# A change to a kernel

A Trainium2 kernel in raw Bass. Each change is traced through the code before it is run; then its result is given, and at the end why.

## The inputs

From the reference program:

~~~python
D_MODEL = 1024
BATCH = 1
SEQ = 512
DEPTH = 1
N_ATTN_HEADS = 8
HEAD_DIM = 64
ATTN_WIDTH = N_ATTN_HEADS * HEAD_DIM
N_CONV_GROUPS = 8
CONV_GROUP_DIM = 64
CONV_WIDTH = N_CONV_GROUPS * CONV_GROUP_DIM
CONV_KSIZE = 3
D_FF = 2816
Q_BLOCK = 128
N_SUBLAYERS = 3
N_MOD = 3
EPS = 1e-6
FFN_RES_WEIGHT = 0.5
MIX_IN_WIDTH = 3 * CONV_WIDTH + 3 * ATTN_WIDTH + 2 * D_MODEL
CHUNK = 64
PLE_DIM = 256
GMLP_GROUPS = 8
GMLP_GROUP_DIM = 128
GMLP_WIDTH = GMLP_GROUPS * GMLP_GROUP_DIM
GMLP_BLOCK = 128
FOX_HEADS = 16
FOX_HEAD_DIM = 64
FOX_WIDTH = FOX_HEADS * FOX_HEAD_DIM
CONV_WIDTH_2 = 3
N_BRANCH = 2
IN_COLS = 2 * GMLP_WIDTH + 3 * FOX_WIDTH + FOX_HEADS + N_BRANCH * D_MODEL
_drawn_inputs = setup_inputs
def setup_inputs(seed=0):
    out = dict(first_inputs(seed))
    for name, value in second_inputs(seed + 1).items():
        if name != "x":
            out[name + "_2"] = value
    return out
def setup_inputs(seed=0):
    import zlib
    import numpy as np
    out = dict(_drawn_inputs(seed))
    spreads = {}
    factors = {'norm1_g': 8.0,
     'norm2_g': 6.278,
     'b_merge': 8.0,
     'norm3_g': 45.82,
     'norm_mix_g_2': 4.313,
     'gmlp_ln_g_2': 8.0,
     'gmlp_ln_b_2': 8.0,
     'norm_ffn_g_2': 12.215,
     'conv_b_2': 12.459,
     'norm_ple_g_2': 200.0,
     'norm_final_g_2': 22.534,
     'gmlp_b_s_2': 3.014,
     'p_2': 8.0,
     'w_ple_2': 8.0,
     'w_ple_gate_2': 8.0}
    for name, (base, spread) in spreads.items():
        noise = np.random.default_rng([zlib.crc32(name.encode()), seed]).standard_normal(out[name].shape)
        drawn = base * np.exp(spread * noise) if base else spread * noise
        out[name] = __import__('jax').numpy.asarray(drawn.astype(out[name].dtype))
    for name, factor in factors.items():
        out[name] = (out[name] * factor).astype(out[name].dtype)
    return out
~~~

## The kernel

This version passes the check below. Parts that the changes do not touch are left out, as marked.

~~~python
from contextlib import ExitStack
import concourse.bass as bass
from concourse import mybir
F32 = mybir.dt.float32
F32R = mybir.dt.float32r
ACT = mybir.ActivationFunctionType
ALU = mybir.AluOpType
AX_X = mybir.AxisListType.X
P = 128
S = 512
D = 1024
DT = D // P
DFF = 2816
FT = DFF // P
ST = S // P
# ... lines 16 to 21 left out
RING = 4
LEAD = 3
SLOT = 8 * P
FFN_PARTS = [(0, 12, (6, 6)), (12, 10, (5, 5))]
Q_OFF = {3: 0, 2: 512, 0: 896, 1: 1024}
K_OFF = {0: 0, 1: 512, 3: 896, 2: 1024}
PACK = 1280
T_PARTS = [((0,), 0, 512), ((1, 3), 512, 512), ((2,), 1024, 256)]
B_DENSE, B_O = 0, 7
B_HEAD = (1, 4)
B_V, B_VT, B_FT = 1, 4, 2
# ... lines 33 to 49 left out
def build(nc, a, out):
# ... lines 51 to 53 left out
    with ctx:
        base_addr = 16512
        cursor = [base_addr]
        def place(name, shape, dt, offset=None):
            size = 4
            for x in shape[1:]:
                size *= x
            at = cursor[0] if offset is None else offset
            if offset is None:
                cursor[0] += (size + 31) // 32 * 32
            t = nc.alloc_sbuf_tensor_at(name, shape, dt, offset=at)
            return t
        def sem(name):
            return ctx.enter_context(nc.semaphore(name))
# ... lines 68 to 73 left out
        ident = place("ident", [P, P], F32)
# ... lines 75 to 79 left out
        cols = place("cols", [P, 3 * P], F32)
        mods = place("mods", [P, 72], F32)
        gains = place("gains", [P, 40], F32)
        cact = place("cact", [P, DT], F32)
        one_col = place("one_col", [P, 1], F32)
        small = place("small", [P, 40], F32)
        eps_col = place("eps_col", [P, 1], F32)
        eps2_col = place("eps2_col", [P, 1], F32)
        tmp = place("tmp", [P, 2 * S], F32)
        sq = place("sq", [P, 2 * S], F32)
        ssq = place("ssq", [P, S], F32)
        late = cursor[0]
        rt = place("rt", [P, S], F32)
        inv = place("inv", [P, S], F32)
        region = cursor[0]
        end = 229344
        row = 4 * S
        def rows(n):
            return region + n * row
        xtok = place("xtok", [P, ST * D], F32, base_addr + 4 * DT * S)
        vrow = place("vrow", [P, 3 * P], F32, base_addr + 8 * DT * S)
        wada = place("wada", [P, DT * 2 * D], F32, rows(0))
        ada_at = end - 8 * row
# ... lines 103 to 108 stand in the diff
        al = place("al", [P, 12 * S], F32R, rows(12))
        prod = place("prod", [P, 2 * S], F32, rows(24))
        assert rows(32) <= ada_at
        def attention_tiles(tag, at, at_pr):
# ... lines 113 to 176 left out
        ps = ctx.enter_context(nc.psum_tensor("ps", [P, 8 * S], F32))
        def bank(b, c0=0, w=S, p0=0, p1=P):
            return ps[p0:p1, b * S + c0:b * S + c0 + w]
# ... lines 180 to 188 left out
        C_BADA, C_N1, C_N2, C_N3, C_BM, C_C = 0, 72, 80, 88, 96, 112
        C_CW0, C_CW1, C_NMIX, C_NFFN, C_NPLE, C_FIN = P, P + 44, P + 88, P + 96, P + 104, P + 112
        C_CW2, C_CB, C_KW = 2 * P, 2 * P + 44, 2 * P + 88
        VROWS = (120, 120, 100)
        GN_MIX, GN_ROOT = 24, 32
        M_NM, M_RS, M_RI, M_G0, M_G2 = 0, 8, 16, 24, 32
        raw_ld = [sem(f"raw_ld{r}") for r in range(RING)]
        slots_taken = sem("slots_taken")
        w_hi = sem("w_hi")
        w_lo = sem("w_lo")
        chunk_done = sem("chunk_done")
        h_new = sem("h_new")
        sq_done = sem("sq_done")
        ssq_add = sem("ssq_add")
        ms_done = sem("ms_done")
        rms_done = sem("rms_done")
        inv_done = sem("inv_done")
        norm_t = sem("norm_t")
# ... lines 207 to 219 stand in the diff
        mods_done = sem("mods_done")
        derived = sem("derived")
        def stage_sems(tag, names):
            return {n: sem(tag + "_" + n) for n in names.split()}
        F = stage_sems("ffn", "pre step gate prod hi lo res")
        ORDER = {"ffn1": 0, "ffn2": 1, "ffn3": 2, "merge1": 0, "merge2": 1}
        A = {"att1": stage_sems("att1", "q_hi q_lo k_hi k_lo vt v_tr v_hi v_lo f s s_free p t t_hi t_lo av o_x o_s o_hi o_lo e ln c"),
# ... lines 227 to 233 stand in the diff
        zeroed = sem("zeroed")
        sq2_done, ssq2_add, root_inv = sem("sq2_done"), sem("ssq2_add"), sem("root_inv")
        scaled = sem("scaled")
        SCALED = {"att2": 0, "ffn3": 4}
        out_done = sem("out_done")
# ... lines 239 to 241 left out
        N_VECS, N_SETUP = 18, 11
        vscr = place("vscr", [P, 3 * P], F32, base_addr + 12 * DT * S - 6 * P * 4)
        sneg, cneg, ones_f = (vscr[:, x * P:(x + 1) * P] for x in range(3))
        gmask = place("gmask", [P, P], F32, rows(13) + 1536)
        def ahead(n, *sems):
# ... lines 247 to 254 stand in the diff
                    A["att1"]["o_s"], A["att2"]["o_s"], A["att1"]["o_lo"], A["att2"]["o_lo"], A["att1"]["s_free"], A["att2"]["p"], A["att2"]["f_tok"],
                    G["v_lo"], G["a_lo"])
        block = ctx.enter_context(nc.Block())
        @block.sync
        def _(sp):
            def load(c, it, src):
                r, kt = c % RING, src.shape[1]
                dst = raw[:, r * SLOT:r * SLOT + kt * P].rearrange("p (k n) -> p k n", n=P)
                sp.wait_ge(w_lo, c + 1 + it)
                sp.sem_inc(slots_taken, 1)
                sp.dma_start(dst, src).then_inc(raw_ld[r], 16)
# ... lines 266 to 276 left out
            def load_attention(name, pairs, w, q0, k0, v0, f0):
                nb = AT_[name]
                with sp.Fori(0, pairs) as p:
                    for n, col in enumerate((q0, k0, v0, f0)):
                        load(nb + n, 4 * p, weight(w, 0, DT, p * P + col))
            def load_merge(name, w_gates, ga0, w_a, w_b):
                nb = AT_[name]
                with sp.Fori(0, DT) as m:
                    load(nb, 4 * m, weight(w_gates, 0, DT, m * P + ga0))
                    load(nb + 1, 4 * m, weight(w_gates, 0, DT, m * P + (ga0 + D)))
                    load(nb + 2, 4 * m, weight(w_a, 0, w_a.shape[0] // P, m * P))
                    load(nb + 3, 4 * m, weight(w_b, 0, w_b.shape[0] // P, m * P))
            def load_square(name, w, col0=0):
                nb = AT_[name]
# ... lines 291 to 298 stand in the diff
                 a["b_merge"][0, 0], a["b_merge"][0, 1], a["c"][0]),
                (a["conv_w_2"][0, 0], a["conv_w_2"][0, 1], a["norm_mix_g_2"][0], a["norm_ffn_g_2"][0],
                 a["norm_ple_g_2"][0], a["final_g"]),
                (a["conv_w_2"][0, 2], a["conv_b_2"][0], a["conv_w"][0, 0], a["conv_w"][0, 1], a["conv_w"][0, 2]),
            )):
                r = 0
                for v in parts:
                    k = v.shape[0] // P
                    sp.dma_start(vrow[r:r + k, t * P:(t + 1) * P], v.rearrange("(r c) -> r c", c=P)).then_inc(vec_ld, 16)
                    r += k
# ... lines 309 to 314 stand in the diff
            wm = a["w_mix_in"][0]
            load_attention("att1", 4, wm, 3 * AW, 4 * AW, 5 * AW, 0)
            nb = AT_["conv1"]
            with sp.Fori(0, AT // 2) as i:
# ... lines 319 to 324 left out
            load(AT_["fgate"], 0, weight(wi, 0, DT, 5 * D))
            load_attention("att2", 8, wi, 2 * D, 3 * D, 4 * D, D)
            nb = AT_["zu"]
            with sp.Fori(0, DT // 4) as i:
# ... lines 329 to 343 left out
        def _(pe):
# ... lines 345 to 348 left out
            def dense(c, it, b, kt, xh, xl, k0=0, first=True, last=True, ready=None):
                r = c % RING
                pe.wait_ge(w_lo, RING + c + 1 + it)
                for k in range(kt):
# ... lines 353 to 356 left out
                    mm = mm3(bank(b), wh[:, w], wl[:, w], xh[:, x], xl[:, x], first and k == 0, last and k == kt - 1)
                mm.then_inc(chunk_done, 1)
            def dense_pair(c, banks, kt, xh, xl, ready, middle=None):
                pe.wait_ge(w_lo, RING + c + 2)
                for k in range(kt):
                    pe.wait_ge(ready[0], ready[1] + k + 1)
                    x = slice(k * S, (k + 1) * S)
                    for n, b in enumerate(banks):
                        r = (c + n) % RING
                        w = slice(r * SLOT + k * P, r * SLOT + (k + 1) * P)
                        mm = mm3(bank(b), wh[:, w], wl[:, w], xh[:, x], xl[:, x], k == 0, k == kt - 1)
# ... lines 368 to 373 left out
            def mean_square(q):
                pe.wait_ge(ssq_add, 9 * q + 10)
                pe.matmul(bank(B_O), mean_w[:, :], ssq[:, :], start=True, stop=True).then_inc(ms_done, 1)
# ... lines 377 to 381 left out
            def ffn(f, conv):
                s_, q, n0, r0 = F, RES_ROUND[f], FT * ORDER[f], DT * ORDER[f]
                for part, ((j0, tiles, kts), (gb, db)) in enumerate(zip(FFN_PARTS, chunks[f])):
# ... lines 385 to 397 left out
                    if f == "ffn1" and part == 0:
                        ada_reduce((2,))
                    if part == 1:
                        pe.wait_ge(s_["res"], 2 + r0 + DT)
                    with pe.Fori(0, DT // 2) as i:
                        for mm in range(2):
                            if part == 0:
                                pe.wait_ge(s_["res"], r0 + mm + 1 + 2 * i)
                            else:
                                pe.wait_ge(h_new, 8 * q + mm + 1 + 2 * i)
                            for x in range(2):
                                k0 = x * kts[0]
# ... lines 410 to 419 stand in the diff
                                      one_col[:, :], start=True, stop=True, skip_group_check=True)
                x.then_inc(ada_red, 1)
            def scores(t, A_, g, hh, kind):
                for i in (3, 2, 0, 1):
                    w = (i + 1) * P
                    dst = bank(B_HEAD[hh], Q_OFF[i], w)
                    q = slice(hh * S + i * P, hh * S + (i + 1) * P)
                    c = slice(hh * S, hh * S + w)
                    pe.matmul(dst, t["qa"][:, q], t["ka"][:, c], start=True, stop=False, skip_group_check=True)
                    pe.matmul(dst, t["qb"][:, q], t["ka" if kind == 1 else "kb"][:, c], start=False, stop=False, skip_group_check=True)
                    mask = neg_strict if kind == 1 else neg_causal
                    mm = pe.matmul(bank(B_HEAD[hh], Q_OFF[i] + i * P, P), ident_r[:, :], mask[:, :], start=False, stop=True,
                                   skip_group_check=True)
                mm.then_inc(A_["s"], 1)
            def turn_probs(t, A_, hh):
                for x, (keys, _, _) in enumerate(T_PARTS):
                    for j in keys:
                        for i in range(j, ST):
                            mm = pe.transpose(bank(B_HEAD[hh], K_OFF[j] + (i - j) * P, P),
# ... lines 439 to 441 left out
            def values(t, A_, p, hh):
                pe.wait_ge(A_["o_s"], 2 * p + (hh + 1))
                for x, (keys, _, _) in enumerate(T_PARTS):
                    pe.wait_ge(A_["t_lo"], 6 * p + (3 * hh + x + 1))
                    for j in keys:
                        v = t["vv"][:, (2 * j + hh) * P:(2 * j + hh + 1) * P]
                        c = slice(K_OFF[j], K_OFF[j] + (ST - j) * P)
                        dst = bank(B_O, j * P, (ST - j) * P)
                        pe.matmul(dst, v, t["pth"][:, c], start=j == 0, stop=False, skip_group_check=True)
                        mm = pe.matmul(dst, v, t["ptl"][:, c], start=False, stop=x == 2, skip_group_check=True)
                mm.then_inc(A_["av"], 1)
            def attention(name, t, kind, pairs, norm, next_first, next_second):
                A_, nb = A[name], AT_[name]
                def turn_values():
                    for j in range(ST):
                        mm = pe.transpose(bank(B_VT, j * P, P), sq[:, j * P:(j + 1) * P], ident[:, :])
# ... lines 458 to 470 left out
                def body(p, last):
# ... lines 472 to 486 left out
                    if kind == 2:
                        for j in range(ST):
                            mm = pe.transpose(bank(B_FT, j * P, P), tmp[:, j * P:(j + 1) * P], ident[:, :])
# ... lines 490 to 520 left out
            def merge(name, xa, xb, kt, ready_a, ready_b):
# ... lines 522 to 534 left out
                with pe.Fori(1, DT) as m:
                    gates(m)
                    branches(m)
            def project(name, xh, xl):
                nb, q, n0 = AT_[name], RES_ROUND[name], DT * ORDER["merge" + name[-1]]
                def tile_of(i, s):
                    pe.wait_ge(h_new, 8 * q + s - 1 + 4 * i)
                    dense(nb + s, 4 * i, 4 + s, DT, xh, xl)
                dense_pair(nb, (4, 5), DT, xh, xl, (MG["lo"], n0 + 1))
                tile_of(0, 2)
                tile_of(0, 3)
                with pe.Fori(1, DT // 4) as i:
                    for s in range(4):
                        tile_of(i, s)
# ... lines 549 to 554 stand in the diff
                    pe.wait_ge(h_new, 2 + m - 3)
# ... lines 556 to 573 stand in the diff
            attention("att1", t1, 1, 4, 1, lambda: conv_in(0, 0), lambda: conv_in(0, 1))
            for m in range(1, AT):
                conv_in(m, 0)
                conv_in(m, 1)
            pe.wait_ge(CV["c"], 2 + AT)
            pe.wait_ge(CV["v"], 2 + AT)
            merge("merge1", (y1h, y1l), (o1h, o1l), AT, (CV["lo"], AT), (A["att1"]["o_lo"], 1 + 4))
            project("out1", m1h, m1l)
            mean_square(2)
            ada_reduce((6, 7, 8))
# ... lines 584 to 587 left out
            def turn_w(m):
                pe.wait_ge(G["mask"], m + 1)
                pe.wait_ge(G["w_lo"], m + 1)
                pe.transpose(bank(4 + m % 2, 0, P), gsm[m % 4][:, 0:P], ident[:, :]).then_inc(G["w_tr"], 1)
            attention("att2", t2, 2, 8, 3, lambda: z_in(0), lambda: z_in(1))
            pe.wait_ge(A["att2"]["f_tok"], 1 + 8)
            def mix_group(i, s):
# ... lines 595 to 598 left out
                for b in range(ST):
                    v = slice(b * P, (b + 1) * P)
                    w = slice((s % 2) * P, (s % 2 + 1) * P)
                    mm = mm3(bank(2 + s % 2, b * P, P), gvh[:, v], gvl[:, v], gwh[:, w], gwl[:, w], True, True)
# ... lines 603 to 623 left out
            for m in range(2):
                for b in range(ST):
                    mm = pe.transpose(bank(4 + m, b * P, P), ptok[:, b * 256 + m * P:b * 256 + (m + 1) * P], ident[:, :])
# ... lines 627 to 637 left out
            for b in range(ST):
                for m in range(DT):
                    mm = pe.transpose(bank(2 * b + m // 4, (m % 4) * P, P), h[:, m * S + b * P:m * S + (b + 1) * P], ident[:, :])
                mm.then_inc(FN["tr"], 1)
        @block.scalar
        def _(act):
# ... lines 644 to 649 left out
            def done(c, it):
                act.wait_ge(chunk_done, RING + c + 1 + it)
            def square_tile(q, m, r):
                act.wait_ge(h_new, m + (8 * q + 3))
                act.wait_ge(ssq_add, m + (9 * q + 1))
                act.activation(sq[:, r * S:(r + 1) * S], tile(h, m), ACT.Square).then_inc(sq_done, 1)
# ... lines 656 to 658 left out
            def root(n, dst=rt, b=B_O, eps=eps_col):
                act.wait_ge(ms_done, n + 1)
                act.activation(dst[:, :], bank(b), ACT.Sqrt, bias=eps[:, 0:1]).then_inc(rms_done, 1)
            def norm(q, k, shift):
                if q > 0:
                    root(q)
                with act.Fori(0, DT // 2) as i:
                    for r in range(2):
                        m = 2 * i + r
                        act.wait_ge(norm_t, 8 * k + r + 1 + 2 * i)
                        act.activation(tile(uh, m), tmp[:, r * S:(r + 1) * S], ACT.Identity,
                                       bias=mods[:, bass.ds(2 * i + (shift + r), 1)]).then_inc(norm_hi, 1)
            def scaled_hi(m, k, g, col):
                act.activation(tile(u2h if k == 3 else uh, m), tile(h, m), ACT.Copy, scale=g[:, bass.ds(m + col, 1)]).then_inc(norm_hi, 1)
            def ffn(f, conv, lift=None):
                s_, q, n0, r0 = F, RES_ROUND[f], FT * ORDER[f], DT * ORDER[f]
                for part, ((j0, tiles, kts), (gb, db)) in enumerate(zip(FFN_PARTS, chunks[f])):
# ... lines 676 to 679 left out
                    with act.Fori(0, tiles // 2) as i:
                        for r in range(2):
# ... lines 682 to 684 left out
                            if conv:
                                act.wait_ge(scaled, 2 * j + (SCALED[f] + 1))
                                act.wait_ge(s_["prod"], 1 + n0 + j)
                                act.activation(tmp[:, buf], bank(2 * r), ACT.Identity, bias=cols[:, bass.ds(2 * i + (C_CB + j0 + r), 1)],
                                               scale=cols[:, bass.ds(2 * i + (C_CW2 + j0 + r), 1)]).then_inc(s_["pre"], 1)
                                split(c + 1 + LEAD, 4 * i)
                                act.wait_ge(scaled, 2 * j + (SCALED[f] + 2))
                                act.activation(sq[:, buf], bank(2 * r + 1), ACT.Identity, bias=cols[:, bass.ds(2 * i + (C_CB + FT + j0 + r), 1)],
                                               scale=cols[:, bass.ds(2 * i + (C_CW2 + FT + j0 + r), 1)]).then_inc(s_["pre"], 1)
# ... lines 694 to 701 left out
                            act.activation(tile(ah, 2 * i + r), prod[:, buf], ACT.Copy).then_inc(s_["hi"], 1)
# ... lines 703 to 712 left out
            def attention(name, t, kind, pairs):
# ... lines 714 to 760 left out
                def probabilities(p, hh):
# ... lines 762 to 765 left out
                    else:
                        act.wait_ge(A_["nm"], 2 * p + (hh + 1))
                        for i in range(ST):
                            c = slice(pr + Q_OFF[i], pr + Q_OFF[i] + (i + 1) * P)
                            x = act.activation(t["pr"][:, c], bank(B_HEAD[hh], Q_OFF[i], (i + 1) * P), ACT.Exp,
                                               bias=small[:, M_NM + 4 * hh + i:M_NM + 4 * hh + i + 1],
                                               accum_out=small[:, M_RS + 4 * hh + i:M_RS + 4 * hh + i + 1])
# ... lines 773 to 787 left out
                def body(p, last):
# ... lines 789 to 815 left out
                    if not last:
                        done(nb + 6, it)
# ... lines 818 to 824 left out
                    act.activation(tile(t["oh"], p), sq[:, S:2 * S], ACT.Copy).then_inc(A_["o_hi"], 1)
                    if not last:
                        done(nb + 7, it)
                        f_out(p + 1)
                first_result(0)
                q_hi()
# ... lines 831 to 837 stand in the diff
                k_hi()
                if kind == 2:
                    normal_hi(2)
# ... lines 841 to 843 left out
                act.activation(sq[:, 0:S], bank(B_V), ACT.Copy).then_inc(A_["vt"], 1)
# ... lines 845 to 863 left out
            def merge(name, mh, bias):
                s_, nb, n0 = MG, AT_[name], DT * ORDER[name]
                act.preload_act_table(ACT.Sigmoid)
                with act.Fori(0, DT) as m:
                    for s, (sg, used) in enumerate(((s_["sa"], s_["t1"]), (s_["sb"], s_["t2"]))):
# ... lines 869 to 871 left out
                        kw = {} if bias is None else {"bias": cols[:, bass.ds(m + (bias + DT * s), 1)]}
                        act.activation(tmp[:, s * S:(s + 1) * S], bank(s), ACT.Sigmoid, **kw).then_inc(sg, 1)
# ... lines 874 to 876 left out
                    act.activation(tile(mh, m), sq[:, 0:S], ACT.Copy).then_inc(s_["hi"], 1)
            def project(name, lift=None):
                nb, q = AT_[name], RES_ROUND[name]
                with act.Fori(0, DT // 4) as i:
                    for s in range(4):
                        split(nb + s + LEAD, 4 * i)
                        square_tile(q, 4 * i + s, s % 2)
                        if lift is not None:
                            scaled_hi(4 * i + s, *lift)
# ... lines 886 to 900 stand in the diff
            ffn("ffn1", False)
            norm(1, 1, 3 * DT)
            attention("att1", t1, 1, 4)
            nb = AT_["conv1"]
            with act.Fori(0, AT // 2) as i:
                for r in range(2):
                    split(nb + 2 * r + LEAD, 4 * i)
                    done(nb + 2 * r, 4 * i)
                    act.wait_ge(CV["v"], 2 * i + (r + 1))
                    act.activation(sq[:, r * S:(r + 1) * S], bank(2 * r), ACT.Copy).then_inc(CV["c"], 1)
                    split(nb + 2 * r + 1 + LEAD, 4 * i)
                    act.wait_ge(CV["y"], 8 * i + (4 * r + 4))
                    act.activation(tile(y1h, 2 * i + r), ycv[:, r * S:(r + 1) * S], ACT.Copy).then_inc(CV["hi"], 1)
# ... lines 914 to 977 left out
            for b in range(ST):
# ... lines 979 to 981 left out
                for x in range(2):
                    act.activation(tmp[:, x * S:(x + 1) * S], bank(2 * b + x), ACT.Square, scale=D ** -0.5,
                                   accum_out=small[:, 2 * b + x:2 * b + x + 1]).then_inc(FN["sq"], 1)
# ... lines 985 to 987 left out
        def _(dve):
# ... lines 989 to 993 left out
            def done(c, it):
                dve.wait_ge(chunk_done, RING + c + 1 + it)
            def clear_sum(q):
                dve.memset(ssq[:, :], 0.0).then_inc(ssq_add, 1)
            def add_square(q, m, r):
                dve.wait_ge(sq_done, m + (8 * q + 1))
                dve.wait_ge(ssq_add, m + (9 * q + 2))
                dve.tensor_tensor(ssq[:, :], ssq[:, :], sq[:, r * S:(r + 1) * S], ALU.add).then_inc(ssq_add, 1)
# ... lines 1002 to 1005 left out
            def inverse(n, count):
                dve.wait_ge(rms_done, n + 1)
                dve.reciprocal(inv[:, :], rt[:, :]).then_inc(inv_done, 1)
                dve.wait_ge(inv_done, count)
            def scale(b):
                dve.tensor_tensor(bank(b), bank(b), inv[:, :], ALU.mult).then_inc(scaled, 1)
            def norm(q, k, gain, shift):
# ... lines 1013 to 1017 left out
                if q == 2:
                    modulation(5, 6, 3)
                    gain_of(2, C_N3, 4)
                    half_gate(2, M_G2, 5)
                with dve.Fori(0, DT // 2) as i:
                    for r in range(2):
                        dve.wait_ge(u_ready, 8 * k + r + 1 + 2 * i)
                        g = gain[0][:, bass.ds(2 * i + (gain[1] + r), 1)]
                        dve.scalar_tensor_tensor(tmp[:, r * S:(r + 1) * S], tile(h, 2 * i + r), g, inv[:, :],
                                                 ALU.mult, ALU.mult).then_inc(norm_t, 1)
                    for r in range(2):
                        m = 2 * i + r
                        dve.wait_ge(norm_hi, 8 * k + r + 1 + 2 * i)
# ... lines 1031 to 1040 stand in the diff
                                         ALU.add, ALU.mult).then_inc(derived, 1)
                dve.wait_ge(derived, n)
            def half_gate(l, col, n):
                v = (3 * l + 2) * DT
                dve.tensor_scalar(small[:, col:col + DT], mods[:, v:v + DT], 0.5, None, ALU.mult).then_inc(derived, 1)
                dve.wait_ge(derived, n)
            def residual(m, b, gate, signal):
                hm = tile(h, m)
                if gate is None:
                    dve.tensor_tensor(hm, hm, bank(b), ALU.add).then_inc(signal, 1)
                else:
                    dve.scalar_tensor_tensor(hm, bank(b), gate[0][:, bass.ds(m + gate[1], 1)], hm, ALU.mult, ALU.add).then_inc(signal, 1)
            def scaled_lo(m, k, g, col):
                dve.wait_ge(norm_hi, m + (8 * k + 1))
                dve.scalar_tensor_tensor(tile(u2l if k == 3 else ul, m), tile(h, m), g[:, bass.ds(m + col, 1)],
                                         tile(u2h if k == 3 else uh, m).bitcast(F32),
                                         ALU.mult, ALU.subtract).then_inc(u_ready, 1)
# ... lines 1058 to 1113 left out
            def attention(name, t, kind, pairs):
# ... lines 1115 to 1127 left out
                def o_sum(p, hh):
                    dve.wait_ge(A_["o_x"], 2 * p + (hh + 1))
                    dve.wait_ge(A_["o_lo"], p + 1)
                    dve.tensor_tensor(sq[own(hh), S:2 * S], bank(B_O, 0, S, hh * HD, (hh + 1) * HD), tmp[own(hh), S:2 * S],
                                      ALU.add).then_inc(A_["o_s"], 1)
                def forget_row(p, hh):
                    o = onehot[0:64, hh:hh + 1] if isinstance(p, int) else onehot[0:64, bass.ds(2 * p + (2 + hh), 1)]
# ... lines 1135 to 1142 stand in the diff
                    dve.tensor_tensor(ncum[32:48, :], sq[0:16, S:2 * S], ncum[0:16, :].bitcast(F32), ALU.subtract).then_inc(FG["done"], 1)
                    dve.wait_ge(FG["done"], 5)
                    for hh in range(2):
                        dve.tensor_scalar(head(t["kb"], other(hh), hh), ncum[:, :].bitcast(F32), onehot[0:64, hh:hh + 1], None,
                                          ALU.mult).then_inc(A_["ncm"], 1)
                def maxima(p, hh):
# ... lines 1149 to 1151 left out
                    for i in range(ST):
                        x = dve.tensor_reduce(small[:, M_NM + 4 * hh + i:M_NM + 4 * hh + i + 1], bank(B_HEAD[hh], Q_OFF[i], (i + 1) * P),
                                              AX_X, ALU.max, negate=True)
                    x.then_inc(A_["nm"], 1)
                def softplus(p, hh):
                    x0, z = t["x"][:, hh * PACK:(hh + 1) * PACK], bank(B_HEAD[hh], 0, PACK)
                    dve.wait_ge(A_["ln"], 2 * p + (hh + 1))
                    dve.scalar_tensor_tensor(x0, z, 0.0, x0, ALU.max, ALU.add).then_inc(A_["c"], 1)
# ... lines 1160 to 1170 left out
                    dve.tensor_tensor(x0, z, x1, ALU.subtract).then_inc(A_["s_free"], 1)
# ... lines 1172 to 1300 left out
            def merge(name, ml):
                s_, nb, n0 = MG, AT_[name], DT * ORDER[name]
                with dve.Fori(0, DT) as m:
# ... lines 1304 to 1314 left out
                    dve.tensor_tensor(sq[:, 0:S], sq[:, 0:S], sq[:, S:2 * S], ALU.add).then_inc(s_["sum"], 1)
                    dve.wait_ge(s_["hi"], m + (n0 + 1))
                    dve.tensor_tensor(tile(ml, m), sq[:, 0:S], tile(mh_of[name], m).bitcast(F32), ALU.subtract).then_inc(s_["lo"], 1)
            def project(name, gate, lift=None):
                nb, q = AT_[name], RES_ROUND[name]
                def rescaled(m, b):
                    g = gate[0][:, bass.ds(m + gate[1], 1)]
                    dve.scalar_tensor_tensor(tile(h, m), tile(h, m), g, bank(b), ALU.mult, ALU.add).then_inc(h_new, 1)
                clear_sum(q)
                with dve.Fori(0, DT // 4) as i:
                    for s in range(4):
                        split(nb + s + LEAD, 4 * i)
                        done(nb + s, 4 * i)
                        if name == "out2":
                            rescaled(4 * i + s, 4 + s)
                        else:
                            residual(4 * i + s, 4 + s, gate, h_new)
                        add_square(q, 4 * i + s, s % 2)
                        if lift is not None:
                            scaled_lo(4 * i + s, *lift)
# ... lines 1335 to 1374 stand in the diff
            modulation(4, 5, 1)
            attention("att1", t1, 1, 4)
            for r in range(2):
                dve.memset(vcv[:, r * (S + 2):r * (S + 2) + 2], 0.0).then_inc(CV["init"], 1)
            dve.wait_ge(CV["init"], 2)
            nb = AT_["conv1"]
            with dve.Fori(0, AT // 2) as i:
                for r in range(2):
# ... lines 1383 to 1386 left out
                    done(nb + 2 * r + 1, 4 * i)
                    dve.tensor_tensor(vcv[:, v0 + 2:v0 + 2 + S], sq[:, r * S:(r + 1) * S], bank(2 * r + 1), ALU.mult).then_inc(CV["v"], 1)
                    dve.wait_ge(CV["v"], 2 * i + (r + 3))
                    kw = [cols[:, bass.ds(2 * i + (C_KW + x * AT + r), 1)] for x in range(3)]
                    dve.tensor_scalar(y, vcv[:, v0:v0 + S], kw[0], None, ALU.mult).then_inc(CV["y"], 1)
# ... lines 1392 to 1407 left out
            dve.tensor_copy(onehot[0:16, :], ident[0:16, 0:16]).then_inc(FG["done"], 1)
            dve.tensor_copy(onehot[32:48, :], ident[32:48, 32:48]).then_inc(FG["done"], 1)
# ... lines 1410 to 1447 left out
                dve.tensor_tensor(gwl[:, w], bank(4 + s % 2, 0, P), gwh[:, w].bitcast(F32), ALU.subtract).then_inc(G["w_lo"], 1)
# ... lines 1449 to 1500 left out
            dve.tensor_reduce(small[:, 8:12], small[:, 0:8].rearrange("p (b x) -> p b x", x=2), AX_X, ALU.add).then_inc(FN["inv"], 1)
# ... lines 1502 to 1510 left out
        def _(pool):
            pool.memset(ident[:, :], 0.0).then_inc(setup, 1)
            pool.memset(mean_w[:, :], 1.0 / D).then_inc(setup, 1)
            pool.memset(one_col[:, :], 1.0).then_inc(setup, 1)
            pool.memset(eps_col[:, :], EPS).then_inc(setup, 1)
            pool.memset(eps2_col[:, :], EPS * EPS).then_inc(setup, 1)
            pool.memset(ones_f, 1.0).then_inc(setup, 1)
# ... lines 1518 to 1520 left out
            pool.affine_select(out=ident[:, :], in_=ident[:, :], compare_op=ALU.not_equal, fill=1.0, base=0,
# ... lines 1522 to 1525 left out
                               pattern=[[-1, P]], channel_multiplier=1).then_inc(setup, 1)
            pool.wait_ge(c_act, 1)
            ring = [ada_ring[:, r * D:(r + 1) * D] for r in range(2)]
# ... lines 1529 to 1541 stand in the diff
                    pool.wait_ge(ada_ld[r], 16 * (n // 2 + 1))
                    if k == 0:
                        pool.tensor_tensor(acc, ring[r], w, ALU.mult).then_inc(ada_add, 1)
                    else:
                        pool.tensor_tensor(ring[r], ring[r], w, ALU.mult).then_inc(ada_mul, 1)
                        pool.wait_ge(ada_mul, 7 * (v - 2) + k)
                        pool.wait_ge(ada_add, n)
                        pool.tensor_tensor(acc, acc, ring[r], ALU.add).then_inc(ada_add, 1)
                    if n + 2 < 7 * DT:
                        pool.wait_ge(ada_add, n + 1)
                        load(n + 2)
            pool.wait_ge(h_new, 2 + 8 * 4)
            pool.dma_start(nbf[:, :], a["b_f_2"][0].rearrange("(h o) -> h o", o=1)).then_inc(FG["init"], 16)
# ... lines 1555 to 1600 left out
~~~

## The check

Each version is built for the chip and then run in the instruction-level simulator with its race detector on. The run must end, and the outputs must be finite and agree with the reference within bounds. A version can fail by a data race, a semaphore race, a deadlock, NaN or inf, wrong values, a read of memory that it has not written, or a refusal by the build. The simulator fills memory that was never written with NaN and refuses most reads of bytes that still belong to an earlier tile.

## Change 1, to the kernel above

~~~diff
--- before.py
+++ after.py
@@ -103,6 +103,8 @@
         ada_ring = place("ada_ring", [P, 4 * S], F32, rows(32))
         ada_homes = (ada_at, ada_at + 2 * row, rows(36), rows(26), rows(28),
                      ada_at, ada_at + 2 * row, ada_at + 4 * row, ada_at + 6 * row)
+        xsq = place("xsq", [P, 3 * D], F32, ada_at + 2 * row)
+        cbc = place("cbc", [P, DT * P], F32, rows(36))
         ada_acc = [place(f"ada_acc{v}", [P, D], F32, x) for v, x in enumerate(ada_homes)]
         assert rows(38) <= ada_at
         ah = place("ah", [P, 12 * S], F32R, rows(0))
@@ -207,13 +209,13 @@
         norm_hi = sem("norm_hi")
         u_ready = sem("u_ready")
         setup = sem("setup")
-        setup_r = sem("setup_r")
         vec_ld, x_ld = sem("vec_ld"), sem("x_ld")
         wada_ld = [sem(f"wada_ld{k}") for k in range(DT // 2)]
         col_tr, col_ready = sem("col_tr"), sem("col_ready")
         c_act = sem("c_act")
         x_tr = sem("x_tr")
-        ada0 = sem("ada0")
+        ada0, ada_x = sem("ada0"), sem("ada_x")
+        x_inv = sem("x_inv")
         ada_ld = [sem(f"ada_ld{r}") for r in range(2)]
         ada_mul, ada_add = sem("ada_mul"), sem("ada_add")
         ada_red = sem("ada_red")
@@ -227,7 +229,7 @@
              "att2": stage_sems("att2", "q_hi q_lo k_hi k_lo vt v_tr v_hi v_lo f f_tr f_tok s s_free nm ri p t t_hi t_lo av o_x o_s o_hi o_lo ncm")}
         CV = stage_sems("conv1", "c v y hi lo init")
         MG = stage_sems("merge", "sa sb t1 t2 sum hi lo")
-        FG = stage_sems("fgate", "y e ln sp cum hi init done")
+        FG = stage_sems("fgate", "y e ln cum hi init done")
         G = stage_sems("gmlp", "vg stat aggr sd ld0 ld1 ld2 ld3 mask0 mask w_tr w_hi w_lo n1 n2 n3 v_hi v_lo mix z bs a a_hi a_lo")
         PL = stage_sems("ple", "ld tr hi lo g sg t h")
         FN = stage_sems("final", "ld tr sq inv y")
@@ -247,8 +249,8 @@
             return [(x, n) for x in sems]
         CREDITS_PE = ahead(RING, chunk_done) + ahead(1, A["att1"]["av"], A["att2"]["av"], A["att2"]["f_tr"], G["mix"])
         CREDITS_ACT = ahead(2, F["gate"], F["hi"], CV["c"], G["z"]) \
-            + ahead(1, MG["sa"], MG["sb"], A["att1"]["p"], A["att2"]["s_free"])
-        CREDITS_DVE = ahead(RING, w_lo) + ahead(8, F["step"]) \
+            + ahead(8, sq_done) + ahead(1, MG["sa"], MG["sb"], A["att1"]["p"], A["att2"]["s_free"])
+        CREDITS_DVE = ahead(RING, w_lo) + ahead(8, F["step"]) + ahead(9, ssq_add) \
             + ahead(2, F["prod"], F["lo"], F["res"]) \
             + ahead(2, h_new, u_ready, CV["v"], G["w_lo"], G["bs"], G["a"], PL["g"], PL["t"]) \
             + ahead(1, ssq_add, ssq2_add, root_inv, MG["t1"], MG["t2"], MG["lo"],
@@ -291,8 +293,6 @@
                 with sp.Fori(0, DT // 4) as i:
                     for s in range(4):
                         load(nb + s, 4 * i, weight(w, 0, DT, 512 * i + (col0 + s * P)))
-            sp.dma_start(xtok[:, :].rearrange("p (b n) -> p b n", b=ST),
-                         a["x"][0].rearrange("(b p) n -> p b n", p=P)).then_inc(x_ld, 16)
             n = 0
             for t, parts in enumerate((
                 (a["b_ada"][0], a["norm1_g"][0], a["norm2_g"][0], a["norm3_g"][0],
@@ -309,6 +309,8 @@
                     n += 1
                 assert r == VROWS[t]
             assert n == N_VECS
+            sp.dma_start(xtok[:, :].rearrange("p (b n) -> p b n", b=ST),
+                         a["x"][0].rearrange("(b p) n -> p b n", p=P)).then_inc(x_ld, 16)
             for k in range(DT):
                 sp.dma_start(wada[:, k * 2 * D:(k + 1) * 2 * D], a["w_ada"][0, k * P:(k + 1) * P, 0:2 * D]).then_inc(wada_ld[k // 2], 16)
             load_ffn("ffn1", a["ffn1_w_gu"][0], a["ffn1_w_down"][0])
@@ -410,10 +412,7 @@
                                 dense(db + 2 * mm + x, 4 * i, 4 + mm, kts[x], ah, al, k0, x == 0, x == 1,
                                       (s_["lo"], 2 + n0 + j0 + k0) if mm == 0 else None)
             def ada_reduce(vs):
-                if vs[0] == 0:
-                    pe.wait_ge(ada0, 16)
-                else:
-                    pe.wait_ge(ada_add, 8 * (vs[-1] - 1 if vs[-1] < 5 else 7))
+                pe.wait_ge(ada_add, 8 * (vs[-1] - 1 if vs[-1] < 5 else 7))
                 for v in vs:
                     for m in range(DT):
                         x = pe.matmul(bank(5 if v == 5 else 6, v * DT + m, 1), ada_acc[v][:, m * P:(m + 1) * P],
@@ -549,6 +548,10 @@
             for sm, n in CREDITS_PE:
                 pe.sem_inc(sm, n)
             pe.wait_ge(setup, N_SETUP)
+            pe.wait_ge(vec_ld, 16 * N_VECS)
+            for t, n in enumerate(VROWS):
+                mm = pe.transpose(bank(7, t * P, n), vrow[0:n, t * P:(t + 1) * P], ident[0:n, 0:n])
+            mm.then_inc(col_tr, 1)
             pe.wait_ge(x_ld, 16)
             for m in range(DT):
                 if m >= 4:
@@ -556,18 +559,30 @@
                 for b in range(ST):
                     mm = pe.transpose(bank(m % 4, b * P, P), xtok[:, b * D + m * P:b * D + (m + 1) * P], ident[:, :])
                 mm.then_inc(x_tr, 1)
-            pe.wait_ge(vec_ld, 16 * N_VECS)
-            for t, n in enumerate(VROWS):
-                mm = pe.transpose(bank(7, t * P, n), vrow[0:n, t * P:(t + 1) * P], ident[0:n, 0:n])
-            mm.then_inc(col_tr, 1)
-            pe.wait_ge(col_ready, 1)
-            mean_square(0)
-            ada_reduce((0, 1))
+            pe.wait_ge(ada0, 1)
+            for k in range(DT):
+                pe.wait_ge(wada_ld[k // 2], 32)
+                for x in range(2):
+                    c0 = (2 * k + 1) * D + x * S
+                    mm = pe.matmul(bank(4 + x), cbc[:, k * P:(k + 1) * P], wada[:, c0:c0 + S], start=k == 0, stop=k == DT - 1,
+                                   skip_group_check=True)
+                if k == 3:
+                    pe.wait_ge(x_inv, 1)
+                    for b in range(ST):
+                        y = pe.matmul(bank(6, b * P, P), tmp[:, b * P:(b + 1) * P], ident[:, :], start=True, stop=True,
+                                      skip_group_check=True)
+                    y.then_inc(ms_done, 1)
+            mm.then_inc(ada_red, 1)
+            pe.wait_ge(ada0, 1 + DT)
+            pe.wait_ge(h_new, 2 + DT)
+            for x in range(2):
+                mm = pe.matmul(bank(2 + x), ones_f, ada_acc[0][:, x * S:(x + 1) * S], start=True, stop=True)
+            mm.then_inc(ada_red, 1)
             ffn("ffn1", False)
             mean_square(1)
             ada_reduce((3, 4))
             ada_reduce((5,))
-            pe.wait_ge(setup_r, 4)
+            pe.wait_ge(col_ready, 4)
             def conv_in(m, x):
                 pe.wait_ge(CV["v"] if x else CV["c"], m + 1)
                 dense(AT_["conv1"] + 2 * m + x, 0, 2 * (m % 2) + x, DT, uh, ul)
@@ -831,7 +846,7 @@
                 if kind == 2:
                     normal_hi(0)
                     normal_hi(1)
-                    act.wait_ge(FG["cum"], 1)
+                    act.wait_ge(FG["cum"], 2)
                     act.activation(ncum[0:16, :], sq[0:16, S:2 * S], ACT.Copy).then_inc(FG["hi"], 1)
                 split(nb + LEAD, 0)
                 first_result(1)
@@ -886,15 +901,22 @@
             for sm, n in CREDITS_ACT:
                 act.sem_inc(sm, n)
             act.preload_act_table(ACT.Silu)
-            act.wait_ge(col_ready, 1)
+            act.wait_ge(col_ready, 5)
             act.activation(cact[:, :], cols[:, C_C:C_C + DT], ACT.Silu).then_inc(c_act, 1)
             act.wait_ge(setup, N_SETUP)
-            with act.Fori(0, DT // 2) as i:
-                for r in range(2):
-                    square_tile(0, 2 * i + r, r)
-            root(0)
-            act.wait_ge(col_ready, 3)
+            act.wait_ge(x_ld, 16)
+            for b in range(ST):
+                dst = xsq[:, b * D:(b + 1) * D] if b < 3 else sq[:, :]
+                act.activation(dst, xtok[:, b * D:(b + 1) * D], ACT.Square, scale=D ** -0.5, accum_out=small[:, b:b + 1])
+            act.activation(small[:, 4:8], small[:, 0:4], ACT.Sqrt, bias=eps_col[:, 0:1]).then_inc(rms_done, 1)
+            act.wait_ge(col_ready, 7)
             act.activation(gains[:, GN_ROOT:GN_ROOT + DT], gains[:, GN_ROOT:GN_ROOT + DT], ACT.Sqrt, bias=eps_col[:, 0:1])
+            act.wait_ge(inv_done, 1)
+            for b in range(ST):
+                x = act.activation(tmp[:, b * P:(b + 1) * P], ones_f, ACT.Copy, scale=small[:, 8 + b:9 + b])
+            x.then_inc(x_inv, 1)
+            act.wait_ge(ms_done, 1)
+            act.activation(inv[:, :], bank(6), ACT.Copy).then_inc(x_inv, 1)
             for c in range(LEAD):
                 split(c, 0)
             norm(0, 0, 0)
@@ -1031,10 +1053,10 @@
                         dve.scalar_tensor_tensor(tile(ul, m), tmp[:, r * S:(r + 1) * S], mods[:, bass.ds(2 * i + (shift + r), 1)],
                                                  tile(uh, m).bitcast(F32), ALU.add, ALU.subtract).then_inc(u_ready, 1)
             def modulation(n, v0, count):
-                dve.wait_ge(ada_red, n)
+                dve.wait_ge(ada_red, n + 1)
                 dve.tensor_tensor(mods[:, v0 * DT:(v0 + count) * DT], bank(5 if v0 == 5 else 6, v0 * DT, count * DT),
                                   cols[:, C_BADA + v0 * DT:C_BADA + (v0 + count) * DT], ALU.add).then_inc(mods_done, 1)
-                dve.wait_ge(mods_done, n)
+                dve.wait_ge(mods_done, n - 1)
             def gain_of(l, c_norm, n):
                 v = (3 * l + 1) * DT
                 dve.scalar_tensor_tensor(gains[:, l * DT:(l + 1) * DT], mods[:, v:v + DT], 1.0, cols[:, c_norm:c_norm + DT],
@@ -1135,8 +1157,8 @@
                     dve.tensor_scalar(head(t["kb"], other(hh), hh), ncum[:, :].bitcast(F32), o, None, ALU.mult).then_inc(A_["ncm"], 1)
                 def forget_sums():
                     dve.wait_ge(FG["ln"], 1)
-                    dve.scalar_tensor_tensor(sq[0:16, 0:S], tmp[0:16, 0:S], 0.0, sq[0:16, 0:S], ALU.max, ALU.add).then_inc(FG["sp"], 1)
-                    dve.wait_ge(FG["sp"], 1)
+                    dve.scalar_tensor_tensor(sq[0:16, 0:S], tmp[0:16, 0:S], 0.0, sq[0:16, 0:S], ALU.max, ALU.add).then_inc(FG["cum"], 1)
+                    dve.wait_ge(FG["cum"], 1)
                     dve.tensor_tensor_scan(sq[0:16, S:2 * S], sq[0:16, 0:S], sq[0:16, 0:S], 0.0, ALU.add, ALU.max).then_inc(FG["cum"], 1)
                 def forget_rows():
                     dve.wait_ge(FG["hi"], 1)
@@ -1335,40 +1357,49 @@
             mh_of = {"merge1": m1h, "merge2": m2h}
             for sm, n in CREDITS_DVE:
                 dve.sem_inc(sm, n)
-            clear_sum(0)
             dve.wait_ge(setup, N_SETUP)
             for x, (d_, s0) in enumerate(((ident_r, ident[:, :]), (ones_r, ones_f), (neg_strict, sneg), (neg_causal, cneg))):
-                dve.tensor_copy(d_[:, :], s0).then_inc(setup_r, 1)
-            for m in range(DT):
-                dve.wait_ge(x_tr, m + 1)
-                dve.tensor_copy(h[:, m * S:(m + 1) * S], bank(m % 4)).then_inc(h_new, 1)
+                dve.tensor_copy(d_[:, :], s0).then_inc(col_ready, 1)
             dve.wait_ge(col_tr, 1)
             for t, n in enumerate(VROWS):
                 x = dve.tensor_copy(cols[:, t * P:t * P + n], bank(7, t * P, n))
             x.then_inc(col_ready, 1)
-            dve.wait_ge(col_ready, 1)
+            dve.wait_ge(col_ready, 5)
             fin, mix = cols[:, C_FIN:C_FIN + DT], cols[:, C_NMIX:C_NMIX + DT]
             dve.tensor_tensor(gains[:, GN_MIX:GN_MIX + DT], fin, mix, ALU.mult).then_inc(col_ready, 1)
             dve.tensor_tensor(gains[:, GN_ROOT:GN_ROOT + DT], fin, fin, ALU.mult).then_inc(col_ready, 1)
-            with dve.Fori(0, DT // 2) as i:
-                for r in range(2):
-                    add_square(0, 2 * i + r, r)
-            inverse(0, 1)
             dve.wait_ge(c_act, 1)
+            dve.tensor_copy(cbc[:, :].rearrange("p (k n) -> p k n", n=P), cact[:, :].unsqueeze(2).to_broadcast([P, DT, P])).then_inc(ada0, 1)
+            for m in range(DT):
+                dve.wait_ge(x_tr, m + 1)
+                dve.tensor_copy(h[:, m * S:(m + 1) * S], bank(m % 4)).then_inc(h_new, 1)
+            dve.wait_ge(rms_done, 1)
+            dve.reciprocal(small[:, 8:12], small[:, 4:8]).then_inc(inv_done, 1)
             for k in range(DT):
                 dve.wait_ge(wada_ld[k // 2], 32)
-                for v in range(2):
-                    acc = ada_acc[v][:, :]
-                    w = wada[:, (2 * k + v) * D:(2 * k + v + 1) * D]
-                    if k == 0:
-                        dve.tensor_scalar(acc, w, cact[:, 0:1], None, ALU.mult).then_inc(ada0, 1)
-                    else:
-                        dve.wait_ge(ada0, 2 * k + v - 1)
-                        dve.scalar_tensor_tensor(acc, w, cact[:, k:k + 1], acc, ALU.mult, ALU.add).then_inc(ada0, 1)
+                acc, w = ada_acc[0][:, :], wada[:, 2 * k * D:(2 * k + 1) * D]
+                if k == 0:
+                    dve.tensor_scalar(acc, w, cact[:, 0:1], None, ALU.mult).then_inc(ada0, 1)
+                else:
+                    dve.wait_ge(ada0, 1 + k)
+                    dve.scalar_tensor_tensor(acc, w, cact[:, k:k + 1], acc, ALU.mult, ALU.add).then_inc(ada0, 1)
             for c in range(LEAD):
                 split(c, 0)
-            modulation(1, 0, 2)
-            gain_of(0, C_N1, 1)
+            for n, (v, b, scratch) in enumerate(((1, 4, sq), (0, 2, tmp))):
+                by_row = scratch[:, :].rearrange("p (m n) -> p m n", n=P)
+                sums = ps[:, b * S:(b + 2) * S].rearrange("p (m n) -> p m n", n=P)
+                dve.wait_ge(ada_red, n + 1)
+                if v == 0:
+                    dve.wait_ge(x_inv, 2)
+                dve.tensor_tensor(by_row, sums, ident[:, :].unsqueeze(1).to_broadcast([P, DT, P]), ALU.mult).then_inc(ada_x, 1)
+                dve.wait_ge(ada_x, 3 * n + 1)
+                dve.tensor_reduce(ssq[:, v * DT:(v + 1) * DT], by_row, AX_X, ALU.add).then_inc(ada_x, 1)
+                dve.wait_ge(ada_x, 3 * n + 2)
+                dve.tensor_tensor(mods[:, v * DT:(v + 1) * DT], ssq[:, v * DT:(v + 1) * DT], cols[:, C_BADA + v * DT:C_BADA + (v + 1) * DT],
+                                  ALU.add).then_inc(ada_x, 1)
+                dve.wait_ge(ada_x, 3 * n + 3)
+                if v == 1:
+                    gain_of(0, C_N1, 1)
             norm(0, 0, (gains, 0), 0)
             ffn("ffn1", False, (small, M_G0))
             norm(1, 1, (gains, DT), 3 * DT)
@@ -1529,13 +1560,13 @@
             def load(n):
                 k, v = n % DT, 2 + n // DT
                 pool.dma_start(ring[n % 2], a["w_ada"][0, k * P:(k + 1) * P, v * D:(v + 1) * D]).then_inc(ada_ld[n % 2], 16)
+            pool.wait_ge(u_ready, 2 + 8)
             load(0)
             load(1)
-            pool.wait_ge(u_ready, 2 + 8)
             for v in range(2, 9):
                 acc = ada_acc[v][:, :]
                 if v == 5:
-                    pool.wait_ge(ada_red, 1)
+                    pool.wait_ge(ada_red, 2)
                 for k in range(DT):
                     r, n = k % 2, 8 * (v - 2) + k
                     w = cact[:, k:k + 1].to_broadcast([P, D])
~~~

### Trace

1. The hunks in order:
- Tiles: `xsq` [P,3D] at `ada_at + 2*row`; `cbc` [P,1024] at `rows(36)`.
- Semaphores: `setup_r` and FG `sp` go; `ada_x` and `x_inv` come.
- Credits: `sq_done` 8 and `ssq_add` 9 are granted up front.
- SP: the `x` load moves behind the 18 vector loads.
- PE: `ada_reduce` loses its `vs[0] == 0` case; vector transposes come first; new matmuls use banks 4, 5, 6, then 2, 3.
- ACT: `FG["cum"]` wait becomes 2; squares of `xtok` give row sums in `small`, then Sqrt, broadcasts into `tmp`, and a copy of bank 6 into `inv`.
- DVE: `modulation` counts shift; `col_ready` absorbs `setup_r`; `cbc`, a reciprocal, a chain for v=0 only, and diagonal extraction are added.
- Pool: ring loads move behind `u_ready`; the v=5 wait becomes 2.

2. Space. A row is 2048 bytes. `xsq` is 12288 bytes, 6 rows, from `end-6*row` to `end`. `ada_acc[0]` occupies `ada_at` to `ada_at+2*row`, so it is disjoint from `xsq`. `wada` is 65536 bytes, rows 0 to 32; `ada_ring` is rows 32 to 36; `cbc` is rows 36 to 38. `assert rows(38) <= ada_at` covers it. `cbc` shares `ada_acc[2]`, which Pool writes only after `pool.wait_ge(u_ready, 2 + 8)`. DVE reaches that after waiting `ada_red`, incremented after the last `cbc` read. This closes.

3. `col_ready`. DVE increments it four times for the copies, once for `cols`, twice for gains. PE waits 4, ACT waits 5 and 7, DVE waits 5. All increments come from one queue in that order, so each threshold names one event.

4. `ada_red`. PE increments it after the k loop (1), after the `ones_f` matmuls (2), then for v=2 (3), (3,4) (4), (5) (5) and (6,7,8) (6). `modulation(4, 5, 1)` waits 5 and `modulation(5, 6, 3)` waits 6. `mods_done` no longer counts the first call, hence `n - 1`. Pool's wait of 2 at v=5 protects `ada_acc[0]`, which shares `ada_at`. The counts agree.

5. Round counts. `ssq_add` starts at 1+9=10, formerly one credit, one clear and eight adds. Round 1 adds one clear (11) and eight adds (19); `mean_square(1)` waits 9+10=19. `sq_done` starts at 8 and `add_square(1,0)` waits 9. `ms_done`, `rms_done` and `inv_done` each still gain one in round 0. `FG["cum"]` reaches 1 at the max/add and 2 at the scan; ACT waits 2.

6. Could the engines wait in a ring? DVE writes `cols` (col_ready 5), then gains (7), then waits `c_act`, which ACT gives after 5. DVE writes `cbc` and copies `h`, with PE's `x_tr` fed by `x_ld`. ACT's Sqrt gives `rms_done`; DVE's reciprocal gives `inv_done`; ACT's `tmp` broadcasts give `x_inv` 1. PE at k=3 waits `x_inv` 1 and gives `ms_done`; ACT copies bank 6 and gives `x_inv` 2. DVE waits `ada_red` 1, then `ada_red` 2 and `x_inv` 2. PE's last pair waits `ada0` 9 (one for `cbc`, eight for the chain) and `h_new` 10. No ring exists.

7. PSUM. Banks 4 and 5 accumulate eight trips, with `start=k == 0` in each bank. Bank 6 receives four disjoint 128-column outputs, each a whole product, so clearing written bits loses nothing. Banks 2 and 3 are rewritten after `h_new` 10, hence after DVE's copies. ACT reads bank 6 after `ms_done`; DVE reads 4 and 5 after `ada_red` 1, while PE may write only 2 and 3. No pair of engines shares a bank.

8. Values. `tmp[k, m]` is the inverse root of token k in every column, and the product with `ident` gives out[m,n] = `tmp[n,m]`, the inverse root of token n on every partition. `cbc` has `cact[p,k]` repeated along columns, so the matmul sums c·W on every partition; the ident mask and the reduction pick column m*128+p. `ones_f` sums `ada_acc[0]` over partitions likewise. The math is right.

9. Scratch. DVE uses `sq` after `rms_done`, which follows ACT's b=3 square into `sq`. It overwrites `tmp` after `x_inv` 2, which follows PE's reads through `ms_done`. Each read on DVE of its own `by_row`, `ssq` or `mods` result has a `wait_ge(ada_x, ...)` with 1, 2, 3 then 4, 5, 6; the chain waits `ada0` 1+k. `xtok`, `vrow` and `ones_f` are finished with before `norm` can reuse their bytes. This closes too.

10. ACT's own reads of its own results. The loop writes `accum_out=small[:, b:b + 1]` for b=0..3, with no `then_inc`. The next line is `act.activation(small[:, 4:8], small[:, 0:4], ACT.Sqrt, ...)`. Is anything between producer and reader? Before the loop come `wait_ge(setup, N_SETUP)` and `wait_ge(x_ld, 16)`; after it, nothing. Trip b=3 writes `small[:,3]` and the very next instruction reads it. The Trainium skill's VectorE page says that queue order does not make a same-engine read-after-write safe, and reports a ScalarE accumulator output read stale when the next op uses it as its `scale`. Here it is the input tensor, but the dependency is of the same kind.

11. Could a later wait rescue it? `rms_done` is incremented by the Sqrt itself, so it orders only consumers. DVE's reciprocal and `act.wait_ge(inv_done, 1)` come after. The following gains Sqrt reads DVE's data behind `col_ready` 7. The later `small[:, 8:12]` reads are ordered by `inv_done`. Only the read of `small[:, 0:4]` stands bare. The file's own discipline elsewhere is a self-wait, as in `dve.wait_ge(ada_x, 3 * n + 1)` and `dve.wait_ge(inv_done, count)`.

12. Weighing. Counts, banks, tile sharing and values all close. The one unordered access is ACT's Sqrt reading the four accumulator columns just written on ACT, on every schedule and early in the run. The race detector should report a data race on `small` there, before any output exists. The remaining doubt is whether the detector treats ScalarE's queue as ordering its own writes before its reads.

Verdict before the run: it fails with a data race (chance of passing: 27 in 100).

### Result

The version failed with a data race.

~~~text
RaceCondition: Single-core race (core 0)
READ(small_66) without proper synchronization with prior op WRITE(small_66) which is Activation instruction #2, but this READ is only synchronized with Activation instructions through #0.
Prior Instruction I-5541 : ACT Activation wait:S[x_ld]>=16 out=[dt.float32@xsq_78_set:[[3072, 128], [1, 1024]], dt.float32@small_66_set:[[40, 128], [1, 1]]] in=[dt.float32@xtok_74_set:[[4096, 128], [1, 1024]], 0, 0.03125, 0] func=ActivationFunctionType.Square 
Current Instruction I-5545 : ACT Activation out=[dt.float32@small_66_set+4:[[40, 128], [1, 4]]] in=[dt.float32@small_66_set:[[40, 128], [1, 4]], dt.float32@eps_col_67_set:[[1, 128], [1, 1]], 1, 0] func=ActivationFunctionType.Sqrt  update:S[rms_done]++1
~~~

## Trying a fix

Step 10 of the trace found it. WRITE(small_66) is the Square with `accum_out=small[:, b:b + 1]`, I-5541 being trip b=0; READ(small_66) is the Sqrt I-5545 on `small[:, 0:4]`. A counted wait on ScalarE is needed; four of the eight `sq_done` credits can supply it.

~~~diff
--- before.py
+++ after.py
@@ -250,5 +250,5 @@
         CREDITS_PE = ahead(RING, chunk_done) + ahead(1, A["att1"]["av"], A["att2"]["av"], A["att2"]["f_tr"], G["mix"])
         CREDITS_ACT = ahead(2, F["gate"], F["hi"], CV["c"], G["z"]) \
-            + ahead(8, sq_done) + ahead(1, MG["sa"], MG["sb"], A["att1"]["p"], A["att2"]["s_free"])
+            + ahead(4, sq_done) + ahead(1, MG["sa"], MG["sb"], A["att1"]["p"], A["att2"]["s_free"])
         CREDITS_DVE = ahead(RING, w_lo) + ahead(8, F["step"]) + ahead(9, ssq_add) \
             + ahead(2, F["prod"], F["lo"], F["res"]) \
@@ -908,5 +908,6 @@
             for b in range(ST):
                 dst = xsq[:, b * D:(b + 1) * D] if b < 3 else sq[:, :]
-                act.activation(dst, xtok[:, b * D:(b + 1) * D], ACT.Square, scale=D ** -0.5, accum_out=small[:, b:b + 1])
+                act.activation(dst, xtok[:, b * D:(b + 1) * D], ACT.Square, scale=D ** -0.5, accum_out=small[:, b:b + 1]).then_inc(sq_done, 1)
+            act.wait_ge(sq_done, 8)
             act.activation(small[:, 4:8], small[:, 0:4], ACT.Sqrt, bias=eps_col[:, 0:1]).then_inc(rms_done, 1)
             act.wait_ge(col_ready, 7)
~~~

Four credits and four Square increments make exactly 8, so the wait before the Sqrt covers all four accumulator columns. The total before round 1 stays 8, so `add_square(1, 0)` still waits for 9. No semaphore or tile is added, and ScalarE issues all eight increments itself ahead of the wait, so the wait cannot deadlock. The remaining risk is a second race that the first hid, in the new setup sequence or in left-out lines; the printed orderings appear closed. Chance of passing: 80 in 100.

The patched version passed the check.

The run confirms that the counted wait ends the reported race and that the credit of 4 plus four increments fits every `sq_done` threshold; the patched version was not run on a chip. It cures the fault: each Square is counted, and the Sqrt needs all four columns, so no order is added beyond that need. No part of the change is given up, and the printed lines show no further place to mend.

## Why change 1 failed

The rule that decides the case comes from the message, and the Trainium skill's VectorE page agrees: queue order does not protect a same-engine read-after-write. Before the change no such read existed. Round 0 passed its squares through `sq_done` to DVE and its sums through `ssq_add` to PE, and ACT took its root from bank `B_O` only after `act.wait_ge(ms_done, n + 1)`.

On a chip, the same page measured a ScalarE accumulator output read stale when the next op used it as `scale`. Here it is the input tensor, so harm is likely for column 3, which is written just before the Sqrt; not run.

The trace in hindsight. The forecast of a data race was right. Steps 10 and 11 decided it: the Sqrt is the instruction straight after the last Square, and no later wait rescues it. Step 12's doubt, whether the detector takes ScalarE's queue as ordering its own writes before its reads, is settled: it does not. The trace singled out b=3; the message names the b=0 write, and the trace's bare read of `small[:, 0:4]` covers both. Step 9's closing on `xtok`, `vrow` and `ones_f` rested partly on left-out lines, and the patched version, which passed, keeps those reads as they were.

To carry over. When a change makes an engine read what an earlier instruction of the same engine wrote, an `accum_out` included, look for a wait or an explicit drain before the reader that cannot pass until the last writer has completed. Where an increment is added to supply that wait, recount every other wait on its semaphore.
